# Transformer trunk: latent attention, dense FFN, window pooling, routed experts

A Trainium2 kernel in raw Bass, and a series of changes to it. Each change is traced through the code, then its result is given.

The sync queue streams weight tiles from HBM into eight staging buffers, with one semaphore `landed[s]` per stage and a plan that numbers every unit and counts the transfers into each stage. Up to the pooling layer, the scalar and vector engines split each tile into a high and a low part for the tensor engine. In the expert part the tensor engine reads the stages directly, in a loop of `jobs` jobs of `C` rows; each unit read raises `expert_used`, and the sync queue waits on that semaphore before it refills a stage. Each job loads `"step"` tiles in four turns and then eight `"tail"` tiles, the last four of which are the first gate and up tiles for the next job's expert. Products, gathered rows and results pass between the engines through `prod_ready`, `xg_landed`, `xT_ready`, `yT_ready` and similar semaphores.

## The inputs

The reference program's inputs, by name, type and shape:

~~~text
x: float32 [1, 512, 1024]
positions: int32 [1, 512]
attn_norm: float32 [2, 1024]
ffn_norm: float32 [2, 1024]
mla_w_down: float32 [1, 1024, 832]
mla_q_norm: float32 [1, 512]
mla_w_uq: float32 [1, 512, 1536]
mla_kv_norm: float32 [1, 256]
mla_w_ukv: float32 [1, 256, 2048]
mla_w_o: float32 [1, 1024, 1024]
pool_w: float32 [1, 4, 256, 256]
pool_scale: float32 [1, 1024]
ffn_w_gate: float32 [1, 1024, 2688]
ffn_w_up: float32 [1, 1024, 2688]
ffn_w_down: float32 [1, 2688, 1024]
moe_router: float32 [1, 1024, 8]
moe_w_gate: float32 [1, 8, 1024, 1344]
moe_w_up: float32 [1, 8, 1024, 1344]
moe_w_down: float32 [1, 8, 1344, 1024]
final_norm: float32 [1024]
~~~

## The kernel

This version passes the check below. Parts that the changes do not touch are left out, as marked.

~~~python
from contextlib import ExitStack
import concourse.bass as bass
import numpy as np
from concourse import mybir
F32 = mybir.dt.float32
F32R = mybir.dt.float32r
BF16 = mybir.dt.bfloat16
I32 = mybir.dt.int32
ACT = mybir.ActivationFunctionType
ALU = mybir.AluOpType
AX = mybir.AxisListType
P = 128
D = 1024
S = 512
T = S // P
KD = D // P
H = 8
NOPE = 128
ROPE = 64
VD = 128
QR = 512
KVR = 256
DOWN = QR + KVR + ROPE
FF = 2688
FT = FF // P
FG = 3
FI = FT // FG
E = 8
FE = 1344
FEF = FE // P
FTAIL = FE - FEF * P
WINDOWS = (2, 4, 8, 16)
WMAX = max(WINDOWS)
GD = D // len(WINDOWS)
EPS = 1e-6
SCALE = (NOPE + ROPE) ** -0.5
NEG = -1e30
THETA = 10000.0
C = 144
CH = C // 2
JMAX = E + 2 * S // (C + 1)
XROWS = (JMAX + 1) * C
ZP = CH
MACTS = FEF + 1
AHEAD = 8
JUNITS = 3 * FEF + 2
ROUND = 1.5 * 2.0 ** 23
TWO_PI = (6.28125, 0.00193500518798828125, 2 * np.pi - 6.28125 - 0.00193500518798828125)
PI_IN = 3.1415925
UNIT = 1024
SLOTS = 8
STAGES = 8
STAGES_OWN = 6
class plan_weights:
    def __init__(self):
        self.at = {}
        flat = []
        def add(name, slots, stages, twice=()):
            for j, (slot, stage) in enumerate(zip(slots, stages)):
                flat.append(((name, j), slot, stage, 2 if j in twice else 1))
        add("down", range(8), (0, 1, 2, 3, 4, 5, 0, 1))
        for _ in range(H // 2):
# ... lines 63 to 67 left out
        self.split = len(flat)
        add("pre", (None,) * 4, (2, 3, 4, 5))
        for _ in range(3):
            for _ in range((FEF - 2) // 2):
                add("step", (None,) * 6, range(6))
            add("tail", (None,) * 8, (0, 1, 6, 7, 2, 3, 4, 5), twice=(1,))
        last, uses, seen = {}, [0] * STAGES, {}
        for n, (place, slot, stage, dmas) in enumerate(flat):
            uses[stage] += dmas
            back = n - last[stage] if stage in last else None
            last[stage] = n
            seen.setdefault(place, []).append((n, uses[stage], back, slot, stage))
        for place, times in seen.items():
            inner = 4 if place[0] == "step" else 1
            backs = [b for _, _, b, _, _ in times if b is not None]
            n0, u0, _, slot, stage = times[0]
            dn, du = (times[1][0] - n0, times[1][1] - u0) if len(times) > 1 else (0, 0)
            jn, ju = (times[inner][0] - n0, times[inner][1] - u0) if len(times) > inner else (0, 0)
            if place[0] == "tail":
                dn = du = 0
            self.at[place] = (n0, u0, dn, du, jn, ju, min(backs) if backs else None, slot, stage)
    def unit(self, name, j, i=0, job=0):
        n0, _, dn, _, jn, _, _, _, _ = self.at[name, j]
        return i * dn + job * jn + n0
    def landed(self, name, j, i=0, job=0):
        _, u0, _, du, _, ju, _, _, _ = self.at[name, j]
        return (i * du + job * ju + u0) * 16
    def back(self, name, j):
        return self.at[name, j][6]
    def slot(self, name, j):
        return self.at[name, j][7]
    def stage(self, name, j):
        return self.at[name, j][8]
def trunk(nc, a, out):
    plan = plan_weights()
    with ExitStack() as ctx:
        def sb(name, shape, dt=F32):
            return ctx.enter_context(nc.sbuf_tensor(name, shape, dt))
        def sem(name):
            return ctx.enter_context(nc.semaphore(name))
        bank = [ctx.enter_context(nc.psum_tensor(f"bank{b}", [P, 512], F32)) for b in range(8)]
# ... lines 109 to 149 left out
        def view(at, n, k=None):
            v = scratch[:, at:at + n]
            return v if k is None else v.rearrange("p (k n) -> p k n", k=k)
# ... lines 153 to 185 left out
        fjunk = view(6144, 1024)
        def stage(s):
            return stage_own[:, s, :] if s < STAGES_OWN else stage_more[:, s - STAGES_OWN, :]
        xbuf = nc.dram_tensor("xbuf", (XROWS, D), F32, kind="Internal").ap()
        ybuf = nc.dram_tensor("ybuf", (JMAX * C, D), F32, kind="Internal").ap()
        landed = [sem(f"landed{s}") for s in range(STAGES)]
        x_landed = [sem(f"x_landed{t}") for t in range(T)]
        gain_landed = sem("gain_landed")
# ... lines 194 to 272 left out
        gains = {"attn0": a["attn_norm"][0:1], "ffn0": a["ffn_norm"][0:1], "attn1": a["attn_norm"][1:2],
                 "ffn1": a["ffn_norm"][1:2], "final": a["final_norm"].rearrange("(o d) -> o d", o=1)}
        rows_of = {"down": a["mla_w_down"][0], "wo": a["mla_w_o"][0]}
        w_uq = a["mla_w_uq"][0].rearrange("(k p) n -> p k n", p=P)
        w_ukv = a["mla_w_ukv"][0].rearrange("(k p) n -> p k n", p=P)
        f_gate, f_up = (a[n][0].rearrange("(k p) n -> p k n", p=P) for n in ("ffn_w_gate", "ffn_w_up"))
        pool_w = a["pool_w"][0].rearrange("g (k p) n -> p (g k) n", p=P)
        m_gate, m_up = (a[n][0].rearrange("e (k p) n -> e p k n", p=P) for n in ("moe_w_gate", "moe_w_up"))
        m_down = a["moe_w_down"][0]
        @block.sync
        def _(sp):
            def load(name, j, pieces, i=0, job=0):
                back = plan.back(name, j)
                if name in ("step", "tail"):
                    sp.wait_ge(expert_used, plan.unit(name, j, i, job) - (back - 1) + (AHEAD - plan.split))
                elif name == "pre":
                    sp.wait_ge(weight_lo, plan.split)
                elif back is not None:
                    sp.wait_ge(weight_lo, plan.unit(name, j, i, job) - (back - 1))
                s = plan.stage(name, j)
                for dst, src in pieces(stage(s)):
                    sp.dma_start(dst, src).then_inc(landed[s], 16)
            def cols(st, k, n):
                return st[:, 0:k * n].rearrange("p (k n) -> p k n", k=k)
            def x_in(t):
                sp.dma_start(h[:, t, :], a["x"][0, t * P:(t + 1) * P, :]).then_inc(x_landed[t], 16)
            def rows(name, k):
                load(name, k, lambda st: [(st[:, 0:rows_of[name].shape[1]], rows_of[name][k * P:(k + 1) * P, :])])
            x_in(0)
            for k in range(4):
                rows("down", k)
            x_in(1)
            for k in range(4, 6):
                rows("down", k)
            x_in(2)
            x_in(3)
            for k in range(6, 8):
                rows("down", k)
            with sp.Fori(0, H // 2) as pair:
                for j in range(2):
                    load("pair", j, lambda st: [(cols(st, 2, 384), w_uq[:, 2 * j:2 * j + 2, bass.ds(pair * 384, 384)])], pair)
                load("pair", 2, lambda st: [(cols(st, 2, 512), w_ukv[:, :, bass.ds(pair * 512, 512)])], pair)
            for k in range(8):
                rows("wo", k)
            with sp.Fori(0, FI) as i:
                for j in range(FG):
                    for q, w in enumerate((f_gate, f_up)):
                        load("ffn", 2 * j + q, lambda st: [(cols(st, 8, P), w[:, :, bass.ds(i * (FG * P) + j * P, P)])], i)
                for j in range(FG):
                    load("ffn", 2 * FG + j,
                         lambda st: [(st, a["ffn_w_down"][0, bass.ds(i * (FG * P) + j * P, P), :])], i)
            for j in range(2):
                load("pool", j, lambda st: [(cols(st, 4, GD), pool_w[:, 4 * j:4 * j + 4, :])])
            def expert_cols(w, e, f, n=P):
                return w[bass.ds(e, 1), :, :, f * P:f * P + n].rearrange("o p k n -> p (o k) n")
            for j, (w, f) in enumerate(((m_gate, 0), (m_up, 0), (m_gate, 1), (m_up, 1))):
                load("pre", j, lambda st: [(cols(st, 8, P), w[0, :, :, f * P:(f + 1) * P])])
            sp.wait_ge(routed, 1)
            sp.wait_ge(scattered, 16 * 2 * T)
            jobs = sp.value_load(table[0:1, 0:1], min_val=E, max_val=JMAX)
            with sp.Fori(0, jobs) as job:
                e = sp.value_load(table[0:1, bass.ds(job + 1, 1)], min_val=0, max_val=E - 1)
                e_next = sp.value_load(table[0:1, bass.ds(job + 2, 1)], min_val=0, max_val=E - 1)
                def columns(w, ee, off):
                    return w[bass.ds(ee, 1), :, :, bass.ds(off, P)].rearrange("o p k n -> p (o k) n")
                def down_rows(off, n=P):
                    return m_down[bass.ds(e, 1), bass.ds(off, n), :].rearrange("o p n -> p (o n)")
                with sp.Fori(0, (FEF - 2) // 2) as i:
                    for s in range(2):
                        off = i * (2 * P) + s * P
                        load("step", 3 * s, lambda st: [(st, down_rows(off))], i, job)
                        load("step", 3 * s + 1, lambda st: [(cols(st, 8, P), columns(m_gate, e, off + 2 * P))], i, job)
                        load("step", 3 * s + 2, lambda st: [(cols(st, 8, P), columns(m_up, e, off + 2 * P))], i, job)
                load("tail", 0, lambda st: [(st, down_rows((FEF - 2) * P))], 0, job)
                load("tail", 1, lambda st: [(cols(st, 8, P)[:, :, q * FTAIL:(q + 1) * FTAIL],
                                             expert_cols(w, e, FEF, FTAIL)) for q, w in enumerate((m_gate, m_up))], 0, job)
                load("tail", 2, lambda st: [(st, down_rows((FEF - 1) * P))], 0, job)
                load("tail", 3, lambda st: [(st[0:FTAIL, :], down_rows(FEF * P, FTAIL))], 0, job)
                for j, (w, f) in enumerate(((m_gate, 0), (m_up, 0), (m_gate, 1), (m_up, 1))):
                    load("tail", 4 + j, lambda st: [(cols(st, 8, P), expert_cols(w, e_next, f))], 0, job)
            for done in out_stored:
                sp.wait_ge(done, 16 * T // 2)
        @block.gpsimd
        def _(pool):
            steps = [0]
            def link(ins):
                steps[0] += 1
                ins.then_inc(pool_step, 1)
                pool.wait_ge(pool_step, steps[0])
            g = nc.gpsimd
            pool.dma_start(gain, gains["attn0"].partition_broadcast(P).rearrange("p o d -> p (o d)")).then_inc(gain_landed, 16)
            pool.dma_start(posi[:, :], a["positions"].rearrange("o (t p) -> p (o t)", p=P),
                           allow_slow_non_contiguous=True).then_inc(pos_landed, 16)
            pool.dma_start(freq, a["rope_freq"].partition_broadcast(P).rearrange("p o d -> p (o d)")
                           ).then_inc(freq_landed, 16)
            pool.dma_start(gain_c[:, 0:QR], a["mla_q_norm"].partition_broadcast(P).rearrange("p o d -> p (o d)")
                           ).then_inc(gainc_landed, 16)
            pool.dma_start(gain_c[:, QR:], a["mla_kv_norm"].partition_broadcast(P).rearrange("p o d -> p (o d)")
                           ).then_inc(gainc_landed, 16)
            pool.dma_start(router[:, :, :], a["moe_router"][0].rearrange("(k p) e -> p k e", p=P),
                           allow_slow_non_contiguous=True).then_inc(router_landed, 16)
            g.memset(eps_t[:, :], EPS)
            g.memset(ident[:, :], 0.0)
            g.memset(ident_b[:, :], 0.0)
            g.memset(causal[:, :], 0.0)
            g.memset(zeros[:, :], 0.0)
            g.memset(ones_b[:, :], 1.0)
            link(g.memset(before_b[:, :], 1.0))
            for m in (ident, ident_b):
                last = g.affine_select(out=m[:, :], in_=m[:, :], compare_op=ALU.not_equal, fill=1.0, base=0,
                                       pattern=[[-1, P]], channel_multiplier=1)
            last.then_inc(consts_ready, 1)
            g.affine_select(out=causal[:, :], in_=causal[:, :], compare_op=ALU.is_ge, fill=NEG, base=0,
                            pattern=[[-1, P]], channel_multiplier=1)
            g.affine_select(out=before_b[:, :], in_=before_b[:, :], compare_op=ALU.is_ge, fill=0.0, base=-1,
                            pattern=[[1, P]], channel_multiplier=-1).then_inc(consts_ready, 1)
            g.iota(iota_e[:, :], [[1, E]], base=0, channel_multiplier=0, allow_small_or_imprecise_dtypes=True
                   ).then_inc(iotas_ready, 1)
            g.iota(iota_j[:, :], [[1, 16]], base=0, channel_multiplier=0, allow_small_or_imprecise_dtypes=True
                   ).then_inc(iotas_ready, 1)
            for n, w in enumerate(WINDOWS):
                g.memset(band[:, n, :], 1.0 / w)
                g.iota(band0[:, n, :], [[1, WMAX]], base=1, channel_multiplier=0, allow_small_or_imprecise_dtypes=True
                       ).then_inc(pool_step, 1)
                steps[0] += 1
            pool.wait_ge(pool_step, steps[0])
            for n, w in enumerate(WINDOWS):
                g.tensor_scalar(band0[:, n, :], band0[:, n, :], float(w), None, ALU.min).then_inc(counts_ready, 1)
            pool.wait_ge(counts_inv, 1)
            for n, w in enumerate(WINDOWS):
                for m, width in ((band, P + WMAX), (band0, WMAX)):
                    link(g.affine_select(out=m[:, n, :], in_=m[:, n, :], compare_op=ALU.is_ge, fill=0.0, base=0,
                                         pattern=[[1, width]], channel_multiplier=-1))
                    link(g.affine_select(out=m[:, n, :], in_=m[:, n, :], compare_op=ALU.is_ge, fill=0.0, base=w - 1,
                                         pattern=[[-1, width]], channel_multiplier=1))
                link(g.tensor_tensor(band[:, n, 0:P], band[:, n, 0:P], ident[:, :], ALU.subtract))
                link(g.tensor_tensor(band0[:, n, :], band0[:, n, :], ident[:, 0:WMAX], ALU.subtract))
            pool.sem_inc(consts_ready, 1)
            pool.wait_ge(down_freed, KD)
            half = (JMAX + 1) // 2 * C
            for rows in (xbuf[0:half, :], xbuf[half:, :], ybuf[E * C:, :]):
                pool.dma_start(rows.rearrange("(p r) (c n) -> p (r c) n", p=ZP, n=P),
                               zeros[0:ZP, :].unsqueeze(1).broadcast_to([ZP, rows.shape[0] // ZP * (D // P), P])
                               ).then_inc(zero_stored, 16)
            pool.wait_ge(pv_done, H)
            pool.wait_ge(pT_dve, H)
            pool.wait_ge(xn_ready, T)
            pool.dma_start(gain, gains["ffn0"].partition_broadcast(P).rearrange("p o d -> p (o d)")).then_inc(gain_landed, 16)
            pool.wait_ge(xn_ready, 2 * T)
            pool.dma_start(gain, gains["attn1"].partition_broadcast(P).rearrange("p o d -> p (o d)")).then_inc(gain_landed, 16)
            pool.dma_start(pscale, a["pool_scale"].partition_broadcast(P).rearrange("p o d -> p (o d)")
                           ).then_inc(pscale_landed, 16)
            pool.wait_ge(xn_ready, 3 * T)
            pool.dma_start(gain, gains["ffn1"].partition_broadcast(P).rearrange("p o d -> p (o d)")).then_inc(gain_landed, 16)
            pool.wait_ge(routed, 1)
            pool.wait_ge(zero_stored, 48)
            for c in range(2 * T):
                pool.indirect_dma_start(out=xbuf, out_offset=bass.IndirectOffsetOnAxis(ap=dest[:, c:c + 1], axis=0),
                                        in_=xn[:, c % T, :], in_offset=None).then_inc(scattered, 16)
            pool.wait_ge(scattered, 16 * 2 * T)
            pool.sem_inc(yn_free, 1)
            pool.dma_start(xg, xbuf[0:C, :].rearrange("(k p) n -> p k n", p=CH)).then_inc(xg_landed, 16)
            jobs = pool.value_load(table[0:1, 0:1], min_val=E, max_val=JMAX)
            with pool.Fori(0, jobs) as job:
                pool.wait_ge(xT_done, job + 1)
                pool.dma_start(xg, xbuf[bass.ds(job * C + C, C), :].rearrange("(k p) n -> p k n", p=CH)
# ... lines 439 to 453 left out
        def _(act):
            s = nc.scalar
            steps = [0]
            def link(ins):
                steps[0] += 1
                ins.then_inc(act_step, 1)
                act.wait_ge(act_step, steps[0])
            def split(name, j, i=0, job=0, n=UNIT, parts=P):
                st, sl = plan.stage(name, j), plan.slot(name, j)
                act.wait_ge(landed[st], plan.landed(name, j, i, job))
                s.copy(w_hi[0:parts, sl, 0:n], stage(st)[0:parts, 0:n]).then_inc(weight_hi, 1)
            def norm_std(q, t, where=junk):
                link(s.activation(where, h[:, t, :], ACT.Square, scale=D ** -0.5, accum_out=sumsq[:, q:q + 1]))
                s.activation(rms[:, q:q + 1], sumsq[:, q:q + 1], ACT.Sqrt, bias=eps_t[:, 0:1]).then_inc(std_ready, 1)
            def norm_hi(q, t):
                act.wait_ge(xnT_done, q + 1)
                for b in range(2):
                    last = s.copy(hnT_hi[:, 4 * b:4 * b + 4, t * P:(t + 1) * P],
                                  bank[b][:, :].rearrange("p (k n) -> p k n", k=4))
                last.then_inc(xnT_hi, 1)
# ... lines 474 to 488 left out
            def c_hi(t):
                act.wait_ge(cT_done, t + 1)
                tok = slice(t * P, (t + 1) * P)
                s.copy(cqT_hi[:, :, tok], bank[2][:, :].rearrange("p (k n) -> p k n", k=4))
                s.copy(ckvT_hi[:, :, tok], bank[3][:, 0:2 * P].rearrange("p (k n) -> p k n", k=2)).then_inc(cT_hi, 1)
# ... lines 494 to 530 left out
                def turned(hd):
                    act.wait_ge(pT_done, pair * 2 + hd + 1)
                    if hd:
                        act.wait_ge(pv_done, pair * 2 + 1)
                    s.copy(probsT[:, 0:512], bank[4 * hd][:, :])
                    s.copy(probsT[:, 896:1280], bank[4 * hd + 2][:, 0:384]).then_inc(pT_act, 1)
                def head_out(hd):
                    act.wait_ge(pv_done, pair * 2 + hd + 1)
                    s.copy(oT_hi[:, bass.ds(pair * 2 + hd, 1), :], bank[4 * hd + 3][:, :].unsqueeze(1)).then_inc(o_hi, 1)
# ... lines 540 to 560 left out
            def ffn_act(i, j):
                act.wait_ge(gu_done, i * FG + j + 1)
                s.activation(f_silu[:, j % 2, :], bank[2 * (j % 2)][:, :], ACT.Silu).then_inc(silu_ready, 1)
                act.wait_ge(prod_ready, i * FG + j + 1)
                s.copy(f_hi[:, j, :], f_act[:, j % 2, :]).then_inc(act_hi, 1)
            def ffn(i, following):
                ffn_act(i, 0)
                for j in range(4, 9):
                    split("ffn", j, i)
                ffn_act(i, 1)
                ffn_act(i, 2)
                following()
# ... lines 573 to 581 left out
            def rows_T(t):
                act.wait_ge(xnT_done, 2 * T + t + 1)
                s.copy(xnT[:, 0:4, :], bank[0][:, :].rearrange("p (k n) -> p k n", k=4)).then_inc(xnT_hi, 1)
# ... lines 585 to 593 left out
            act.sem_inc(y_ready, 1)
            jobs = act.value_load(table[0:1, 0:1], min_val=E, max_val=JMAX)
            with act.Fori(0, jobs) as job:
                used = job * JUNITS + AHEAD
                def silu(par, count):
                    act.wait_ge(expert_used, used + count)
                    s.activation(e_silu[:, par, :], bank[2 * par][:, 0:C], ACT.Silu).then_inc(silu_ready, 1)
# ... lines 601 to 627 left out
        def _(pe):
            t_ = nc.tensor
            def mm3(dst, st_hi, st_lo, mv_hi, mv_lo, start, stop, check=False):
                t_.matmul(dst, st_lo, mv_hi, start=start, stop=False, skip_group_check=check)
                t_.matmul(dst, st_hi, mv_lo, start=False, stop=False, skip_group_check=check)
                return t_.matmul(dst, st_hi, mv_hi, start=False, stop=stop, skip_group_check=check)
            def weights(name, j, i=0, job=0):
                pe.wait_ge(weight_lo, plan.unit(name, j, i, job) + 1)
                return plan.slot(name, j)
            def transposes(src, banks):
                for k in range(8):
                    last = t_.transpose(bank[banks[k // 4]][:, k % 4 * P:k % 4 * P + P], src[:, k * P:(k + 1) * P], ident[:, :])
                return last
            def norm_T(q, t):
                pe.wait_ge(xn_ready, q + 1)
                if q:
                    pe.wait_ge(xnT_hi, q)
                    pe.wait_ge(xnT_lo, q)
                transposes(xn[:, t, :], (0, 1)).then_inc(xnT_done, 1)
            def tok(t):
                return slice(t * P, (t + 1) * P)
# ... lines 649 to 653 left out
                def part(k, half):
                    lo, hi = ((0, QR), (QR, DOWN))[half]
                    sl = weights("down", k)
                    return mm3(bank[b + half][:, 0:hi - lo], hnT_hi[:, k, tok(t)], hnT_lo[:, k, tok(t)],
                               w_hi[:, sl, lo:hi], w_lo[:, sl, lo:hi], k == 0, k == KD - 1)
# ... lines 659 to 686 left out
                def wq(part, k, lo, hi):
                    m = (w_hi, w_lo)[part][:, sl[k // 2], 0:768].rearrange("p (k n) -> p k n", k=2)
                    return m[:, k % 2, lo:hi]
                def wq_rope(part, k):
                    m = (w_hi, w_lo)[part][:, sl[k // 2], 0:768].rearrange("p (k h n) -> p k h n", k=2, h=2)
                    return m[:, k % 2, :, NOPE:NOPE + ROPE]
                def wkv(part, k, lo, hi):
                    m = (w_hi, w_lo)[part][:, sl[2], :].rearrange("p (k n) -> p k n", k=2)
                    return m[:, k, lo:hi]
                def wv(part, k):
                    m = (w_hi, w_lo)[part][:, sl[2], :].rearrange("p (k h n) -> p k h n", k=2, h=2)
                    return m[:, k, :, NOPE:NOPE + VD]
                def q_head(hd, b):
                    for k in range(4):
                        last = mm3(bank[b][:, :], wq(0, k, hd * 192, hd * 192 + NOPE), wq(1, k, hd * 192, hd * 192 + NOPE),
                                   cqT_hi[:, k, :], cqT_lo[:, k, :], k == 0, k == 3)
                    last.then_inc(proj_done, 1)
                def k_head(hd, b):
                    for k in range(2):
                        last = mm3(bank[b][:, :], wkv(0, k, hd * 256, hd * 256 + NOPE), wkv(1, k, hd * 256, hd * 256 + NOPE),
                                   ckvT_hi[:, k, :], ckvT_lo[:, k, :], k == 0, k == 1)
                    last.then_inc(proj_done, 1)
# ... lines 709 to 769 left out
                def part(k, half):
                    sl = weights("wo", k)
                    at = slice(512 * half, 512 * half + 512)
                    return mm3(bank[b + half][:, :], oT_hi[:, k, tok(t)], oT_lo[:, k, tok(t)],
                               w_hi[:, sl, at], w_lo[:, sl, at], k == 0, k == H - 1)
# ... lines 775 to 817 left out
                dst = bank[d % 4]
                chunk = [xn[:, t, d * P:(d + 1) * P] for t in range(T)]
                t_.matmul(dst[:, 0:WMAX], chunk[0], band0[:, g, :], start=True, stop=False, skip_group_check=True)
                t_.matmul(dst[:, WMAX:P + WMAX], chunk[0], band[:, g, WMAX:], start=False, stop=False, skip_group_check=True)
                for t in range(1, T):
                    n = P + WMAX if t < T - 1 else P
                    last = t_.matmul(dst[:, t * P:t * P + n], chunk[t], band[:, g, 0:n], start=False, stop=t == T - 1,
                                     skip_group_check=True)
                last.then_inc(z_done, 1)
            def mix(t):
                if t >= 2:
                    pe.wait_ge(h_mix, t - 1)
                for g in range(4):
                    sl = weights("pool", g // 2)
                    for k in range(2):
                        at = ((g % 2) * 2 + k) * GD
                        last = mm3(bank[4 + 2 * (t % 2) + g // 2][:, g % 2 * GD:g % 2 * GD + GD],
                                   zT_hi[:, 2 * g + k, tok(t)], zT_lo[:, 2 * g + k, tok(t)],
                                   w_hi[:, sl, at:at + GD], w_lo[:, sl, at:at + GD], k == 0, k == 1)
                last.then_inc(mix_done, 1)
            def logits(t):
                norm_T_at = 2 * T + t
                pe.wait_ge(xn_ready, 3 * T + t + 1)
                pe.wait_ge(xnT_hi, norm_T_at)
                pe.wait_ge(xnT_lo, norm_T_at)
                transposes(xn[:, t, :], (0, 1)).then_inc(xnT_done, 1)
                pe.wait_ge(xnT_hi, norm_T_at + 1)
                pe.wait_ge(xnT_lo, norm_T_at + 1)
                for k in range(KD):
                    last = t_.matmul(bank[2][:, t * E:(t + 1) * E], xnT[:, k, :], router[:, k, :], start=k == 0, stop=k == KD - 1)
                if t == T - 1:
                    last.then_inc(logits_done, 1)
            pe.wait_ge(router_landed, 16)
            pe.wait_ge(z_lo, KD)
            mix(0)
            for t in range(1, T):
                mix(t)
                logits(t - 1)
            logits(T - 1)
            pe.wait_ge(chosen, 1)
            for t in range(T):
                for c in range(t + 1):
                    last = t_.matmul(bank[3][:, t * E:(t + 1) * E], (before_b if c == t else ones_b)[:, :], picked[:, c, :],
                                     start=c == 0, stop=c == t)
            for c in range(T):
                last = t_.matmul(bank[3][:, T * E:(T + 1) * E], ones_b[:, :], picked[:, c, :], start=c == 0, stop=c == T - 1)
            last.then_inc(rank_done, 1)
            def x_T(at):
                pe.wait_ge(xg_landed, at * 16)
                for k in range(KD):
                    b, k0 = ((1, 0), (7, 3), (3, 6))[k // 3]
                    for q in range(2):
                        col = (k - k0) * C + q * CH
                        last = t_.transpose(bank[b][:, col:col + CH], xg[:, q, k * P:(k + 1) * P], ident[0:CH, 0:CH])
                last.then_inc(xT_done, 1)
            def landed_unit(name, j, i=0, job=0):
                st = plan.stage(name, j)
                pe.wait_ge(landed[st], plan.landed(name, j, i, job))
                return stage(st)
            def columns(dst, w):
                for k in range(KD):
                    last = t_.matmul(dst[:, 0:C], w[:, k * P:(k + 1) * P], xT[:, k, :], start=k == 0, stop=k == KD - 1)
                return last.then_inc(expert_used, 1)
            def gate_up(name, j, par, i=0, job=0):
                for q in range(2):
                    columns(bank[2 * par + q], landed_unit(name, j + q, i, job))
            def down_tile(name, j, par, prod, i=0, job=0, first=False, final=False):
                pe.wait_ge(prod_ready, prod)
                w = landed_unit(name, j, i, job)
                n = FTAIL if final else P
                for k in range(KD):
                    col = k % 3 * C
                    last = t_.matmul(bank[4 + k // 3][:, col:col + C], w[0:n, k * P:(k + 1) * P], e_act[0:n, par, :],
                                     start=first and k % 3 == 0, stop=final, skip_group_check=True)
                last.then_inc(expert_used, 1)
            pe.wait_ge(routed, 1)
            pe.sem_inc(expert_used, AHEAD)
            x_T(1)
            pe.wait_ge(xT_ready, 1)
            gate_up("pre", 0, 0)
            for q in range(2):
                landed_unit("pre", 2 + q)
            jobs = pe.value_load(table[0:1, 0:1], min_val=E, max_val=JMAX)
            with pe.Fori(0, jobs) as job:
                acts = job * MACTS + FT
                turns = (FEF - 2) // 2 - 1
                for q in range(2):
                    columns(bank[2 + q], stage(plan.stage("pre", 2 + q)))
                pe.wait_ge(y_ready, job + 1)
                down_tile("step", 0, 0, acts + 1, 0, job, first=True)
                gate_up("step", 1, 0, 0, job)
                with pe.Fori(0, turns) as i:
                    down_tile("step", 3, 1, acts + i * 2 + 2, i, job)
                    gate_up("step", 4, 1, i, job)
                    down_tile("step", 0, 0, acts + i * 2 + 3, i + 1, job)
                    gate_up("step", 1, 0, i + 1, job)
                down_tile("step", 3, 1, acts + (2 * turns + 2), turns, job)
                gate_up("step", 4, 1, turns, job)
                down_tile("tail", 0, 0, acts + FEF - 1, 0, job)
                columns(bank[0], landed_unit("tail", 1, 0, job))
                pe.wait_ge(prod_ready, acts + FEF)
                x_T(job + 2)
                down_tile("tail", 2, 1, acts + FEF, 0, job)
                down_tile("tail", 3, 0, acts + MACTS, 0, job, final=True)
                pe.wait_ge(xT_ready, job + 2)
                gate_up("tail", 4, 0, 0, job)
                for q in range(2):
                    landed_unit("tail", 6 + q, 0, job)
                pe.wait_ge(yT_ready, job + 1)
                for q in range(2):
                    for k in range(KD):
                        last = t_.transpose(bank[4 + 2 * q + k // 4][0:CH, k % 4 * P:k % 4 * P + P], yT[:, k, q * CH:(q + 1) * CH],
                                            ident[:, :])
                last.then_inc(y_nat_done, 1)
        @block.vector
        def _(dve):
            v = nc.vector
            steps = [0]
            def link(ins):
                steps[0] += 1
                ins.then_inc(dve_step, 1)
                dve.wait_ge(dve_step, steps[0])
            def split(name, j, i=0, job=0, n=UNIT, parts=P):
                st, sl = plan.stage(name, j), plan.slot(name, j)
                dve.wait_ge(weight_hi, plan.unit(name, j, i, job) + 1)
                v.tensor_tensor(w_lo[0:parts, sl, 0:n], stage(st)[0:parts, 0:n], w_hi[0:parts, sl, 0:n],
                                ALU.subtract).then_inc(weight_lo, 1)
            dve.wait_ge(pos_landed, 16)
            dve.wait_ge(freq_landed, 16)
            link(v.tensor_copy(posf, posi[:, :]))
            link(v.tensor_tensor(angle, posf.unsqueeze(2).broadcast_to([P, T, 32]),
                                 freq.unsqueeze(1).broadcast_to([P, T, 32]), ALU.mult))
            link(v.tensor_scalar(turns, angle, 1 / (2 * np.pi), ROUND, ALU.mult, ALU.add))
            link(v.tensor_scalar(turns, turns, ROUND, None, ALU.subtract))
            for part in TWO_PI:
                link(v.scalar_tensor_tensor(angle, turns, -part, angle, ALU.mult, ALU.add))
            link(v.tensor_scalar(over, angle, np.pi / 2, 2 * np.pi, ALU.is_gt, ALU.mult))
            link(v.scalar_tensor_tensor(folded, angle, np.pi / 2, over, ALU.add, ALU.subtract))
            v.tensor_scalar(trig_arg[:, 0], angle, PI_IN, -PI_IN, ALU.min, ALU.max)
            v.tensor_scalar(trig_arg[:, 1], folded, PI_IN, -PI_IN, ALU.min, ALU.max)
            link(v.tensor_scalar(over, angle, -1.0, None, ALU.mult))
            v.tensor_scalar(trig_arg[:, 2], over, PI_IN, -PI_IN, ALU.min, ALU.max).then_inc(trig_ready, 1)
            dve.wait_ge(counts_ready, len(WINDOWS))
            v.reciprocal(band0[:, :, :], band0[:, :, :]).then_inc(counts_inv, 1)
            def norm_rows(q, t):
                dve.wait_ge(std_ready, q + 1)
                col = q if q < 4 * T else q - 4 * T
                link(v.reciprocal(rms[:, col:col + 1], rms[:, col:col + 1]))
                dve.wait_ge(gain_landed, 16 * (q // T + 1))
                v.scalar_tensor_tensor(xn[:, t, :], h[:, t, :], rms[:, col:col + 1], gain, ALU.mult, ALU.mult
                                       ).then_inc(xn_ready, 1)
            def norm_lo(q, t):
                dve.wait_ge(xnT_hi, q + 1)
                for b in range(2):
                    at = (slice(None), slice(4 * b, 4 * b + 4), slice(t * P, (t + 1) * P))
                    last = v.tensor_tensor(hnT_lo[at], bank[b][:, :].rearrange("p (k n) -> p k n", k=4), hnT_hi[at],
                                           ALU.subtract)
                last.then_inc(xnT_lo, 1)
            def rotate(out_, tmp, q, heads, t):
                n = len(range(*t.indices(T)))
                shape = [P, n, heads, ROPE]
                half = [P, n, heads, ROPE // 2]
                v.tensor_tensor(out_, q, cos_t[:, t, :].unsqueeze(2).broadcast_to(shape), ALU.mult)
                v.tensor_tensor(tmp[..., 0:32], q[..., 32:64], sin_t[:, t, 0:32].unsqueeze(2).broadcast_to(half), ALU.mult)
                link(v.tensor_tensor(tmp[..., 32:64], q[..., 0:32], sin_t[:, t, 32:64].unsqueeze(2).broadcast_to(half),
                                     ALU.mult))
                return v.tensor_tensor(out_, out_, tmp, ALU.add)
            def latents(t):
                dve.wait_ge(c_std, t + 1)
                v.reciprocal(rms[:, 16 + t:17 + t], rms[:, 16 + t:17 + t])
                link(v.reciprocal(rms[:, 20 + t:21 + t], rms[:, 20 + t:21 + t]))
                b = 4 + 2 * (t % 2)
                c = cn[:, t % 2, :]
                v.scalar_tensor_tensor(c[:, 0:QR], bank[b][:, :], rms[:, 16 + t:17 + t], gain_c[:, 0:QR], ALU.mult, ALU.mult)
                v.scalar_tensor_tensor(c[:, QR:QR + KVR], bank[b + 1][:, 0:KVR], rms[:, 20 + t:21 + t], gain_c[:, QR:],
                                       ALU.mult, ALU.mult)
                kr = c[:, QR + KVR:DOWN]
                link(rotate(kr.unsqueeze(1).unsqueeze(1), krope_tmp[:, 0, :].unsqueeze(1).unsqueeze(1),
                            bank[b + 1][:, KVR:KVR + ROPE].unsqueeze(1).unsqueeze(1), 1, slice(t, t + 1)))
                v.tensor_copy(c[:, DOWN:DOWN + ROPE], kr).then_inc(c_ready, 1)
            def latents_lo(t):
                dve.wait_ge(cT_hi, t + 1)
                tok = slice(t * P, (t + 1) * P)
                v.tensor_tensor(cqT_lo[:, :, tok], bank[2][:, :].rearrange("p (k n) -> p k n", k=4), cqT_hi[:, :, tok],
                                ALU.subtract)
                v.tensor_copy(krT[:, tok], bank[3][:, 2 * P:3 * P])
                v.tensor_tensor(ckvT_lo[:, :, tok], bank[3][:, 0:2 * P].rearrange("p (k n) -> p k n", k=2),
                                ckvT_hi[:, :, tok], ALU.subtract).then_inc(cT_lo, 1)
# ... lines 1006 to 1052 left out
                    def largest(qb):
                        col = 4 * hd + qb
                        dve.wait_ge(scores_done, pair * 8 + col + 1)
                        v.tensor_reduce(neg_max[:, col:col + 1], bank[col][:, 0:(qb + 1) * P], AX.X, ALU.max, negate=True
                                        ).then_inc(max_ready, 1)
# ... lines 1058 to 1071 left out
                def turned(hd):
                    dve.wait_ge(pT_done, pair * 2 + hd + 1)
                    if hd:
                        dve.wait_ge(pv_done, pair * 2 + 1)
                    v.tensor_copy(probsT[:, 512:896], bank[4 * hd + 1][:, 0:384]).then_inc(pT_dve, 1)
                def head_out(hd):
                    dve.wait_ge(o_hi, pair * 2 + hd + 1)
                    at = bass.ds(pair * 2 + hd, 1)
                    v.tensor_tensor(oT_lo[:, at, :], bank[4 * hd + 3][:, :].unsqueeze(1), oT_hi[:, at, :],
                                    ALU.subtract).then_inc(o_lo, 1)
# ... lines 1082 to 1110 left out
            def ffn_act(i, j):
                n = i * FG + j + 1
                dve.wait_ge(silu_ready, n)
                v.tensor_tensor(f_act[:, j % 2, :], f_silu[:, j % 2, :], bank[2 * (j % 2) + 1][:, :], ALU.mult
                                ).then_inc(prod_ready, 1)
                dve.wait_ge(act_hi, n)
                v.tensor_tensor(f_lo[:, j, :], f_act[:, j % 2, :], f_hi[:, j, :], ALU.subtract).then_inc(act_lo, 1)
# ... lines 1118 to 1137 left out
            def rows_T(t):
                dve.wait_ge(xnT_done, 2 * T + t + 1)
                v.tensor_copy(xnT[:, 4:8, :], bank[1][:, :].rearrange("p (k n) -> p k n", k=4)).then_inc(xnT_lo, 1)
# ... lines 1141 to 1156 left out
            def tab(n, width=T * E):
                return route[:, n * 32:n * 32 + width]
            def by_expert(n):
                return tab(n).rearrange("p (t e) -> p t e", t=T)
            def per_token(x):
                return x.unsqueeze(2).broadcast_to([P, T, E])
            def per_expert(x):
                return x.unsqueeze(1).broadcast_to([P, T, E])
# ... lines 1165 to 1175 left out
            def pick(logits, top, at, onehot):
                link(v.tensor_reduce(top, logits, AX.X, ALU.max))
                link(v.tensor_tensor(eq, logits, per_token(top), ALU.is_equal))
                link(v.tensor_tensor(eq, eq, per_expert(index), ALU.mult))
                link(v.tensor_reduce(at, eq, AX.X, ALU.min))
                link(v.tensor_tensor(onehot, per_expert(index), per_token(at), ALU.is_equal))
# ... lines 1182 to 1213 left out
            def x_out(at):
                dve.wait_ge(xT_done, at)
                for b, k0, k1 in ((1, 0, 3), (7, 3, 6), (3, 6, 8)):
                    last = v.tensor_copy(xT[:, k0:k1, :], bank[b][:, 0:(k1 - k0) * C].rearrange("p (k n) -> p k n", n=C))
                last.then_inc(xT_ready, 1)
            x_out(1)
            dve.wait_ge(routed, 1)
            jobs = dve.value_load(table[0:1, 0:1], min_val=E, max_val=JMAX)
            with dve.Fori(0, jobs) as job:
                def product(f, par):
                    dve.wait_ge(silu_ready, job * MACTS + f + (FT + 1))
                    v.tensor_tensor(e_act[:, par, :], e_silu[:, par, :], bank[2 * par + 1][:, 0:C], ALU.mult
                                    ).then_inc(prod_ready, 1)
# ... lines 1227 to 1246 left out
_INS = ["x", "positions", "attn_norm", "ffn_norm", "mla_w_down", "mla_q_norm", "mla_w_uq", "mla_kv_norm", "mla_w_ukv",
        "mla_w_o", "pool_w", "pool_scale", "ffn_w_gate", "ffn_w_up", "ffn_w_down", "moe_router", "moe_w_gate", "moe_w_up",
        "moe_w_down", "final_norm"]
def kernel(**inputs):
# ... lines 1251 to 1255 left out
    args = {name: nc.dram_tensor(f"in_{name}", v.shape, mybir.dt.from_np(v.dtype), kind="ExternalInput").ap()
            for name, v in arrays.items()}
    out = nc.dram_tensor("out_0", (1, S, D), F32, kind="ExternalOutput").ap()
# ... lines 1259 to 1262 left out
~~~

## The check

Each version is built for the chip and then run in the instruction-level simulator with its race detector on. The run must end, and the outputs must be finite and agree with the reference within bounds. A version can fail by a data race (a PSUM bank conflict among them), a semaphore race, a deadlock, NaN or inf, wrong values, a read of memory that it has not written, or a refusal by the build. The simulator fills memory that was never written with NaN and refuses most reads of bytes that still belong to an earlier tile.

## Change 1, to the kernel above

~~~diff
--- before.py
+++ after.py
@@ -350,6 +350,9 @@
                 load("tail", 3, lambda st: [(st[0:FTAIL, :], down_rows(FEF * P, FTAIL))], 0, job)
                 for j, (w, f) in enumerate(((m_gate, 0), (m_up, 0), (m_gate, 1), (m_up, 1))):
                     load("tail", 4 + j, lambda st: [(cols(st, 8, P), expert_cols(w, e_next, f))], 0, job)
+            for q in range(2):
+                sp.wait_ge(landed[plan.stage("pre", 2 + q)],
+                           jobs * (16 * plan.at["tail", 6 + q][5]) + plan.landed("pre", 2 + q))
             for done in out_stored:
                 sp.wait_ge(done, 16 * T // 2)
         @block.gpsimd
@@ -895,14 +898,14 @@
             x_T(1)
             pe.wait_ge(xT_ready, 1)
             gate_up("pre", 0, 0)
-            for q in range(2):
-                landed_unit("pre", 2 + q)
             jobs = pe.value_load(table[0:1, 0:1], min_val=E, max_val=JMAX)
             with pe.Fori(0, jobs) as job:
                 acts = job * MACTS + FT
                 turns = (FEF - 2) // 2 - 1
                 for q in range(2):
-                    columns(bank[2 + q], stage(plan.stage("pre", 2 + q)))
+                    st = plan.stage("pre", 2 + q)
+                    pe.wait_ge(landed[st], job * (16 * plan.at["tail", 6 + q][5]) + plan.landed("pre", 2 + q))
+                    columns(bank[2 + q], stage(st))
                 pe.wait_ge(y_ready, job + 1)
                 down_tile("step", 0, 0, acts + 1, 0, job, first=True)
                 gate_up("step", 1, 0, 0, job)
@@ -921,8 +924,6 @@
                 down_tile("tail", 3, 0, acts + MACTS, 0, job, final=True)
                 pe.wait_ge(xT_ready, job + 2)
                 gate_up("tail", 4, 0, 0, job)
-                for q in range(2):
-                    landed_unit("tail", 6 + q, 0, job)
                 pe.wait_ge(yT_ready, job + 1)
                 for q in range(2):
                     for k in range(KD):
~~~

The tensor engine's waits for the second gate and up tiles move from before the loop and the end of each job to the top of each job, and the sync queue gains final waits on the same semaphores. Two things are to be checked: whether the new threshold on `landed[st]` counts every load through job `job`, and whether the last job's `"tail"` loads are awaited before the kernel ends.

`add("step", (None,) * 6, range(6))` puts `"step"` 4 and 5 on stages 4 and 5, and the `"tail"` stage list ends in 4, 5. A job has (FEF - 2) // 2 = 4 step turns, so each of these stages takes 4 + 1 = 5 transfers per job, and index 5 of `plan.at["tail", 6 + q]` is that 5. The threshold is the `"pre"` count plus 80 per job: the `"pre"` load for job 0, the `"tail"` load of job j - 1 for job j. The next load there, `"step"` 4 or 5, has `back` 6 and waits on `expert_used` for the matmuls behind this wait. No later transfer can fill the count early, so reaching it means the tile has landed.

The last job's `"tail"` 6 and 7 have no reader. After its loop `sp` waits for `jobs` times 80 plus the `"pre"` count, which on each of the two semaphores is the sum of all its increments. The queue therefore ends behind those two loads; `"tail"` 4 and 5 are awaited inside `gate_up("tail", 4, 0, 0, job)`.

Verdict: it passes the check.

Result: the version passed the check.

## Change 2, on top of change 1

~~~diff
--- before.py
+++ after.py
@@ -350,9 +350,6 @@
                 load("tail", 3, lambda st: [(st[0:FTAIL, :], down_rows(FEF * P, FTAIL))], 0, job)
                 for j, (w, f) in enumerate(((m_gate, 0), (m_up, 0), (m_gate, 1), (m_up, 1))):
                     load("tail", 4 + j, lambda st: [(cols(st, 8, P), expert_cols(w, e_next, f))], 0, job)
-            for q in range(2):
-                sp.wait_ge(landed[plan.stage("pre", 2 + q)],
-                           jobs * (16 * plan.at["tail", 6 + q][5]) + plan.landed("pre", 2 + q))
             for done in out_stored:
                 sp.wait_ge(done, 16 * T // 2)
         @block.gpsimd
@@ -924,6 +921,8 @@
                 down_tile("tail", 3, 0, acts + MACTS, 0, job, final=True)
                 pe.wait_ge(xT_ready, job + 2)
                 gate_up("tail", 4, 0, 0, job)
+                for q in range(2):
+                    landed_unit("tail", 6 + q, 0, job)
                 pe.wait_ge(yT_ready, job + 1)
                 for q in range(2):
                     for k in range(KD):
~~~

The change drops the sync queue's closing waits on `landed` and puts the tensor engine's two `landed_unit("tail", 6 + q, 0, job)` waits back at the end of each job. Two things are to be checked: whether those waits cover the last job's loads now that `sp` does not, and whether their thresholds agree with the next job's wait before `columns(bank[2 + q], ...)`.

`landed_unit("tail", 6 + q, 0, job)` waits for `plan.landed`, which is (job * 5 + u0) * 16. Stages 4 and 5 each take four `"step"` loads and one `"tail"` load per job, so this u0 lies five transfers past that of `"pre"` 2 + q. With `job` at `jobs` - 1 the threshold is the `"pre"` count plus `jobs` times 80, the total that `sp` ever adds. The tensor engine thus stands behind the last two loads before its final transposes. It cannot block them: with `back` 8 they need only the last turn's `"step"` 4 and 5 used, and those matmuls precede the wait.

The top wait asks for `job` times 80 plus the `"pre"` count. Job 0 therefore waits for the `"pre"` load itself. The end of job j asks for (j + 1) times 80 plus the `"pre"` count, which is the value that the top of job j + 1 asks for. The two thresholds are equal, and `columns(bank[2 + q], stage(st))` follows both.

Verdict: it passes the check.

Result: the version passed the check.

## Change 3, on top of change 1

~~~diff
--- before.py
+++ after.py
@@ -898,6 +898,8 @@
             x_T(1)
             pe.wait_ge(xT_ready, 1)
             gate_up("pre", 0, 0)
+            for q in range(2):
+                landed_unit("pre", 2 + q)
             jobs = pe.value_load(table[0:1, 0:1], min_val=E, max_val=JMAX)
             with pe.Fori(0, jobs) as job:
                 acts = job * MACTS + FT
@@ -924,6 +926,8 @@
                 down_tile("tail", 3, 0, acts + MACTS, 0, job, final=True)
                 pe.wait_ge(xT_ready, job + 2)
                 gate_up("tail", 4, 0, 0, job)
+                for q in range(2):
+                    landed_unit("tail", 6 + q, 0, job)
                 pe.wait_ge(yT_ready, job + 1)
                 for q in range(2):
                     for k in range(KD):
~~~

The change adds the tensor engine's `landed_unit` waits before the loop and at the end of each job, beside the existing waits at the top of each job and on the sync queue. Two things are to be checked: whether `expert_used` lets `sp` issue the awaited `"tail"` loads before the tensor engine stops for them, and whether the repeated waits on `landed[st]` ask for counts actually reached.

Numbered from `plan.split`, `"tail"` 6 and 7 of job j are units 34 + 32j and 35 + 32j. Their `back` is 8, so `sp` issues them once `expert_used` reaches 35 + 32j and 36 + 32j. The semaphore starts with `AHEAD` = 8 and gains one per unit. Through `gate_up("tail", 4, 0, 0, job)` the tensor engine has issued 34 + 32j units, which brings it to 42 + 32j. The loads need nothing behind the new wait. Before the loop, `"pre"` 2 and 3 wait for the same `weight_lo` count as `"pre"` 0 and 1, which `gate_up("pre", 0, 0)` already awaits.

Each of these loads is one transfer adding 16, and `wait_ge` consumes nothing. Before the loop and at the top of job 0 the threshold is the `"pre"` count. At the end of job j and the top of job j + 1 it is that count plus 80 * (j + 1), for five transfers per job. `sp` closes on the same value as the end of the last job. Every count is reached by transfers already issuable.

Verdict: it passes the check.

Result: the version passed the check.

## Change 4, on top of change 3

~~~diff
--- before.py
+++ after.py
@@ -898,8 +898,6 @@
             x_T(1)
             pe.wait_ge(xT_ready, 1)
             gate_up("pre", 0, 0)
-            for q in range(2):
-                landed_unit("pre", 2 + q)
             jobs = pe.value_load(table[0:1, 0:1], min_val=E, max_val=JMAX)
             with pe.Fori(0, jobs) as job:
                 acts = job * MACTS + FT
~~~

The change deletes the tensor engine's two `landed_unit("pre", 2 + q)` waits before the job loop and leaves the waits at the top and end of each job. Two things are to be checked: whether the wait at the top, with `job` at zero, covers both `"pre"` loads before `columns(bank[2 + q], ...)`, and whether the waits left order every later load into those stages before its read.

At the top of a job the tensor engine waits on `landed[st]` for `job * (16 * plan.at["tail", 6 + q][5]) + plan.landed("pre", 2 + q)`. With `job` at zero the product vanishes and the threshold is exactly `plan.landed("pre", 2 + q)`, on the semaphores of stages 4 and 5 for q = 0 and 1. `columns(bank[2 + q], stage(st))` comes right after. Between the deleted lines and the loop stands only `jobs = pe.value_load(...)`, which reads `table` and neither stage. Both `"pre"` tiles have landed before their first read.

Later, stages 4 and 5 receive `"step"` 4 and 5 in four turns and `"tail"` 6 and 7. `gate_up("step", 4, 1, i, job)` covers turns 0 to 2 and the call with `turns` = 3 the fourth; each calls `landed_unit` before its matmuls. The `"tail"` pair is awaited at the end of job j with the `"pre"` count plus 80 * (j + 1), the value that the top of job j + 1 asks for. The last pair has that end wait and `sp`'s closing wait, so every load stands behind a wait.

Verdict: it passes the check.

Result: the version passed the check.
